# A change to a kernel

A Trainium2 kernel in raw Bass. Each change is traced through the code before it is run; then its result is given, and at the end why.

## The inputs

From the reference program:

~~~python
D_MODEL = 1024
BATCH = 1
SEQ = 256
DEPTH = 2
SB_HEADS = 8
SB_HEAD_DIM = D_MODEL // SB_HEADS
SB_WIDTH = SB_HEADS * SB_HEAD_DIM
SB_BLOCK = 128
S5_WIDTH = D_MODEL // 2
S5_GROUP = 16
S5_GROUPS = S5_WIDTH // S5_GROUP
S5_STATE = 64
S5_DT_MIN = 1e-3
S5_DT_MAX = 1e-1
EVEN_IN = 4 * SB_WIDTH + 2 * S5_WIDTH
EVEN_MIX = SB_WIDTH + S5_WIDTH
GLA_HEADS = 4
GLA_KEY = D_MODEL // 2
GLA_VAL = D_MODEL
GLA_DK = GLA_KEY // GLA_HEADS
GLA_DV = GLA_VAL // GLA_HEADS
GLA_RANK = 16
GLA_TAU = 16.0
GLA_CHUNK = 64
ODD_IN = 2 * GLA_KEY + 2 * GLA_VAL + GLA_RANK
N_EVEN = (DEPTH + 1) // 2
N_ODD = DEPTH // 2
EPS = 1e-6
ATT_PATTERNS = ((128, 1), (512, 4), (2048, 16))
N_ATT_GROUPS = 3
ATT_HEADS_PER_GROUP = 4
ATT_HEAD_DIM = 128
ATT_QKV = N_ATT_GROUPS * ATT_HEADS_PER_GROUP * ATT_HEAD_DIM
ATT_OUT = ATT_HEADS_PER_GROUP * ATT_HEAD_DIM
ATT_BLOCK = 128
RET_HEADS = 4
RET_QK_DIM = D_MODEL // RET_HEADS
RET_V_DIM = D_MODEL // RET_HEADS
RET_QK = RET_HEADS * RET_QK_DIM
def setup_inputs(seed=0):
    out = dict(first_inputs(seed))
    for name, value in second_inputs(seed + 1).items():
        if name != "x":
            out[name + "_2"] = value
    return out
def setup_inputs(seed=0):
    import zlib
    import numpy as np
    out = dict(_drawn_inputs(seed))
    spreads = {}
    factors = {'even_norm_g': 3.888,
     'sb_q_norm_g': 8.0,
     'sb_k_norm_g': 8.0,
     's5_lambda_re': 64.0,
     's5_lambda_im': 38.144,
     's5_log_dt': 39.336,
     's5_b_re': 54.432,
     's5_b_im': 55.984,
     's5_c_re': 54.288,
     's5_c_im': 53.336,
     's5_b_glu': 8.0,
     'odd_norm_g': 2.777,
     'gla_b_gate': 2.793,
     'gla_o_norm_g': 5.865,
     'norm_w_2': 8.0,
     'b_ada_2': 8.0,
     'ret_gn_w_2': 8.0,
     'final_norm_w_2': 32.703}
    for name, (base, spread) in spreads.items():
        noise = np.random.default_rng([zlib.crc32(name.encode()), seed]).standard_normal(out[name].shape)
        drawn = base * np.exp(spread * noise) if base else spread * noise
        out[name] = __import__('jax').numpy.asarray(drawn.astype(out[name].dtype))
    for name, factor in factors.items():
        out[name] = (out[name] * factor).astype(out[name].dtype)
    return out
~~~

## The kernel

This version passes the check below. Parts that the changes do not touch are left out, as marked.

~~~python
import math
from contextlib import ExitStack
import numpy as np
import concourse.bass as bass
from concourse import mybir
F32 = mybir.dt.float32
F32R = mybir.dt.float32r
I32 = mybir.dt.int32
ALU = mybir.AluOpType
ACT = mybir.ActivationFunctionType
AX = mybir.AxisListType.X
P = 128
KP = 2
NRAW, NHL = 5, 3
AHEAD = 2
# ... lines 16 to 38 left out
    def of(self, *key):
        return self.sem, self.value[key]
# ... lines 41 to 43 left out
    def wait_ge(self, sem, value):
        if self.seen.get(sem.name, 0) < value:
            self.seen[sem.name] = value
            self.eng.wait_ge(sem, value)
# ... lines 48 to 51 left out
    def mark(self, events, *key):
        events.count += 1
        assert events.value[key] == events.count, (events.sem.name, key, events.value[key], events.count)
        self.prev = (events.sem, events.count)
        return events.sem, 1
# ... lines 57 to 100 left out
UNSCALED = (1,)
def program(nc, t, out):
    ctx = ExitStack()
    with ctx:
# ... lines 105 to 108 left out
        def events(name, keys):
            return Events(sem(name), keys)
        X = sb("X", [P, 2, 1024])
        HTh, HTl = sb("HTh", [P, 8, 256], F32R), sb("HTl", [P, 8, 256], F32R)
# ... lines 113 to 117 left out
        TK = sb("TK", [P, 2, 2, 512])
        CI = sb("CI", [P, 256])
# ... lines 120 to 126 left out
        IDENT, ONES = CI[:, 0:128], CI[:, 128:256]
        HN = TK[:, :, :, :].rearrange("p a b c -> p a (b c)")
# ... lines 129 to 138 left out
            def take(self, *dims):
                n = int(np.prod(dims))
                a = AR[:, self.at:self.at + n]
                self.at += n
                assert self.at <= ARW, self.at
                if len(dims) == 2:
                    a = a.rearrange("p (a b) -> p a b", a=dims[0])
                elif len(dims) == 3:
                    a = a.rearrange("p (a b c) -> p a b c", a=dims[0], b=dims[1])
                return a
# ... lines 149 to 156 left out
        co, at = {}, 0
# ... lines 158 to 162 left out
        QT, KT = A0.take(8, 256), A0.take(8, 256)
# ... lines 164 to 175 left out
        TC, TS = A0.take(16, 64), A0.take(16, 64)
# ... lines 177 to 200 left out
        Acols, Bcols = [cols(8) for _ in range(2)], [cols(8) for _ in range(2)]
# ... lines 202 to 226 left out
        HN32 = flat(OR).rearrange("p (a b) -> p a b", a=8)
# ... lines 228 to 248 left out
        def group(name, kind, w, c0, n, ks, lhs, into, first=True, final=True):
# ... lines 250 to 268 left out
        for name, c0 in L0_ORDER:
# ... lines 270 to 277 left out
        for name, c0, n in L1_ORDER:
# ... lines 279 to 287 left out
        H0 = [len(pieces), len(pieces) + 108]
# ... lines 289 to 304 left out
        NP = len(pieces)
# ... lines 306 to 330 left out
        HI, LO = events("hi", range(NP)), events("lo", range(NP))
# ... lines 332 to 336 left out
        before = {n: ring[i - NHL] for i, n in enumerate(ring) if i >= NHL}
# ... lines 338 to 341 left out
        def w_in(n):
            w = KP * pieces[n]["n"]
            return (RAW[:, n % NRAW, 0:w],) + tuple(x[:, 0:w] for x in parts(n))
        made = {2 * n - 1: [n + AHEAD] for n in range(1, NP - AHEAD)}
# ... lines 346 to 352 stand in the diff
            return s_raw[n % NRAW], 16 * (n // NRAW + 1)
        l_x = [sem(f"l_x{i}") for i in range(2)]
        (l_cols, l_ci, l_cr, l_pos, l_br, l_tri, l_sbm, l_gm, l_res, l_wg, l_atm, l_dec, l_g0, l_g1,
         l_fw, l_cb, l_u4) = (sem(n) for n in ("l_cols l_ci l_cr l_pos l_br l_tri l_sbm l_gm l_res l_wg l_atm l_dec "
# ... lines 357 to 363 left out
        done, bank_of = {}, {}
        def side(*name):
            return side_done, done[name]
        L2, H4 = range(2), range(4)
        ROWS = events("rows", [1])
        SUMSQ = events("sumsq", [(0, 0), (0, 1)] + [(l, ti, n) for l in range(1, 5) for ti in L2 for n in L2])
        RSTD = events("rstd", [(l, ti) for l in range(5) for ti in L2 if (l, ti) != (1, 0)])
        HN_V = events("hn_v", [(l, ti) for l in (0, 2, 3) for ti in L2])
        HN_P, HN_A = events("hn_p", [(0, ti) for ti in L2]), events("hn_a", [(l, ti) for l in (2, 3) for ti in L2])
        TURNS = ([(0, ti, 2 * q + r) for q in L2 for ti in L2 for r in L2]
# ... lines 374 to 381 stand in the diff
        GA = events("gemm_act", [(n, ti) for n in ("u", "v0", "v1", "gv0", "gv1") for ti in L2]
                    + [(n, l, i, ti) for l in L2 for n, i, _ in H_ORDER if n in ("qa", "ka", "va", "vr")
                       for ti in L2])
# ... lines 385 to 390 left out
        turned = ([("sb", 0, 0), ("sb", 0, 2), ("sb", 1, 0), ("sb", 1, 2), ("glu", 0), ("glu", 2)]
# ... lines 392 to 394 left out
        YT_HI, YT_LO = events("yt_hi", turned), events("yt_lo", turned)
# ... lines 396 to 400 left out
        SB_Z = events("sb_z", [(b, h) for b in L2 for h in H4])
        SB_LN = events("sb_ln", [(b, i) for b in L2 for i in L2])
        SB_SP = events("sb_sp", [(b, i) for b in L2 for i in L2])
        SB_W = events("sb_w", [(b, h) for b in L2 for h in H4])
# ... lines 405 to 414 left out
        S5_M2 = events("s5_m2", [(q, r) for q in H4 for r in L2])
        S5_IN = events("s5_in", [(x, q) for q in H4 for x in ("a1", "a2", "c1", "c2")])
        S5_G = events("s5_g", L2)
        S5_H = events("s5_h", H4)
        S5_Y = events("s5_y", H4)
        GELU_A = events("gelu_a", [("sq", 0), ("sq", 1), ("th", 0), ("th", 1), ("hi", 0), ("hi", 1)])
        GELU_V = events("gelu_v", [("u", 0), ("u", 1), ("y", 0), ("y", 1), ("lo", 0), ("lo", 1)])
# ... lines 422 to 426 left out
        MOD = events("mod", [(0, "c"), (0, 4), (1, "c"), (0, 5), (1, 4), (1, 5)])
# ... lines 428 to 457 left out
        def tensor_program():
# ... lines 459 to 461 left out
            def take(name, freed_by, hold=False):
                count[0] += 1
                while count[0] % 4 in held:
                    count[0] += 1
                b = count[0] % 4
                if b in free:
                    pe.wait_ge(*free[b])
                free[b] = freed_by
                if hold:
                    held.add(b)
                bank_of[name] = B[b]
                return B[b]
            def told(*name):
                count[1] += 1
                done[name] = count[1]
                return side_done, 1
# ... lines 478 to 530 left out
            def split_half(n, ti):
# ... lines 532 to 542 left out
                for c in range(KP):
# ... lines 544 to 548 left out
                    else:
                        pe.wait_ge(*HT_LO.of(layer_of(p["group"]), ti, k // 2))
# ... lines 551 to 584 left out
            for n in groups:
                if n in ("o0a", "o0b", "o0d"):
                    ready[n] = lambda k: [YT_LO.of("sb", k // 4, k % 4 // 2 * 2)]
                elif n == "glu":
                    ready[n] = lambda k: [GELU_V.of("lo", k // 2)]
# ... lines 590 to 597 left out
                elif n[0] == "o2":
                    ready[n] = lambda k, l=n[1]: [YT_LO.of("mrg", l, k // 2 * 2)]
                elif n[0] == "close":
                    ready[n] = lambda k, l=n[1] - 2: [YT_LO.of("mrg", l, k // 2 * 2)]
# ... lines 602 to 629 stand in the diff
                    pe.wait_ge(*S5_P.of("dd"))
                    nc.tensor.matmul(ps[:, :], IDENT[0:32, :], DD.rearrange("p a b -> p (a b)"), start=True, stop=False,
                                     skip_group_check=True)
                    pe.wait_ge(*S5_BLOCK.of("him"))
                ps = bank_of["near",]
# ... lines 635 to 638 left out
                if part == 3:
                    ins.then_inc(*told("near"))
            def s5_turn(q):
                if q == 1:
                    held.clear()
                for r in range(2):
                    ps = take(("m2", q, r), S5_M2.of(q, r))
                    for j in range(4):
                        ins = nc.tensor.transpose(ps[:, 128 * j:128 * j + 128], H[r][:, 4 * q + j, :], IDENT)
                    ins.then_inc(*told("m2", q, r))
            def s5_in(q):
# ... lines 650 to 657 left out
                ins.then_inc(*told("s5in", q))
            def s5_out(q):
# ... lines 660 to 667 left out
                ins.then_inc(*told("s5y", q))
# ... lines 669 to 691 left out
            def sb_values(b):
# ... lines 693 to 695 left out
                for h in range(4):
# ... lines 697 to 699 left out
                    if h == 3:
                        ins.then_inc(*told("sbo", b, 0))
                    nc.tensor.matmul(ps[1][:, c], Z[:, h, 128:256], v[:, 0, :], start=True, stop=False)
                    ins = nc.tensor.matmul(ps[1][:, c], Z[:, h, 256:384], v[:, 1, :], start=False, stop=True)
                    if h == 3:
                        ins.then_inc(*told("sbo", b, 1))
# ... lines 706 to 718 left out
            def gla_rank():
# ... lines 720 to 723 left out
                ins.then_inc(*told("rt"))
            def gla_gate():
                for h2 in range(2):
# ... lines 727 to 733 left out
                    ins.then_inc(*told("la", h2))
            def gla_keys(ti):
# ... lines 736 to 739 left out
                ins.then_inc(*told("kd", ti))
            def gla_scores(ti):
# ... lines 742 to 747 left out
                ins.then_inc(*told("gs", ti))
            def gla_states(c):
                ti, pr = c // 2, slice(64 * (c % 2), 64 * (c % 2) + 64)
                for h2 in range(2):
# ... lines 752 to 758 left out
                    ins.then_inc(*told("gst", c, h2))
            def gla_values(ti, h2):
# ... lines 761 to 773 left out
                ins.then_inc(*told("go", ti, h2))
# ... lines 775 to 779 left out
            def att_scores(l, h):
# ... lines 781 to 788 left out
                ins.then_inc(*told("as", l, h))
            def att_turn(l, h):
                pe.wait_ge(*ATT_P.of(l, h, 1))
                for i in range(3):
# ... lines 793 to 796 left out
                    ins.then_inc(*told("ap", l, h, i))
            def att_values(l, h):
# ... lines 799 to 811 left out
                ins.then_inc(*told("ao", l, h))
# ... lines 813 to 817 left out
            def ret_scores(l, h):
# ... lines 819 to 826 left out
                ins.then_inc(*told("rs", l, h))
            def ret_values(l, h):
# ... lines 829 to 834 left out
                nc.tensor.matmul(ps[:, 256:512], ATD[:, 256:384], v[:, 1, :], start=False, stop=True).then_inc(
                    *told("ro", l, h))
            def ret_turn(l, c):
                ps = take(("yt", "ret", l, c), YT_LO.of("ret", l, c))
                pe.wait_ge(*RET_G.of(l, 1))
                turn_into(ps, lambda ti, j: OR[:, ti, 128 * (c + j):128 * (c + j) + 128]).then_inc(
                    *told("yt", "ret", l, c))
            def mrg_turn(l, c):
                ps = take(("yt", "mrg", l, c), YT_LO.of("mrg", l, c))
                pe.wait_ge(*MRG.of(l, c // 4, 1))
                turn_into(ps, lambda ti, j: M[:, ti, 128 * (c + j):128 * (c + j) + 128]).then_inc(
                    *told("yt", "mrg", l, c))
            for q in range(2):
                for ti in range(2):
                    norm_turn(0, ti, q)
            for time in range(2 * groups["zr"]["at"]):
# ... lines 851 to 853 left out
                if time in AT_TURN1:
                    norm_turn(1, *AT_TURN1[time])
# ... lines 856 to 870 left out
                    sb_values(AT_SB_VALUES.index(time))
                for b, c in AT_SB_TURN.get(time, ()):
                    sb_turn(b, c)
                if time == AT_GLU + 3:
# ... lines 875 to 880 stand in the diff
                if time == AT_GLA["gate"]:
                    gla_gate()
                if time in AT_GLA["keys"]:
                    gla_keys(AT_GLA["keys"].index(time))
# ... lines 885 to 889 left out
                    gla_values(*divmod(AT_GLA["values"].index(time), 2))
                if time in AT_GLA["turn"]:
                    gla_turn(AT_GLA["turn"][time])
# ... lines 893 to 898 stand in the diff
                    if time in AT_ATT["scores"]:
                        att_scores(l, AT_ATT["scores"].index(time))
                    if time in AT_ATT["turn"]:
# ... lines 902 to 917 left out
        def scalar_program():
            def copy(out_, ps, **kw):
                return nc.scalar.activation(out_, ps, ACT.Copy, **kw)
            def hi(n):
                raw, wh, _ = w_in(n)
                act.wait_ge(*raw_landed(n))
                if n in before:
                    act.wait_ge(*read(before[n]))
                copy(wh, raw).then_inc(*act.mark(HI, n))
            def yt_hi(c, *name):
                act.wait_ge(*S5_H.of(3))
                act.wait_ge(*side("yt", *name))
                copy(YTh[:, c:c + 2, :], pair(bank_of[("yt",) + name])).then_inc(*act.mark(YT_HI, *name))
            def yt_hi_scaled(dst, c, scale, *name):
                act.wait_ge(*side("yt", *name))
                ps = pair(bank_of[("yt",) + name])
                copy(dst[:, c, :], ps[:, 0, :], scale=scale(0))
                copy(dst[:, c + 1, :], ps[:, 1, :], scale=scale(1)).then_inc(*act.mark(YT_HI, *name))
            def scaled(l, ti):
                act.wait_ge(*RSTD.of(l, ti))
# ... lines 938 to 965 stand in the diff
                elif n == 1:
                    act.wait_ge(*RES_V.of(l, ti, "x", 1))
                else:
                    act.wait_ge(*RES_P.of(l, ti))
                i = 2 * n + ti
                nc.scalar.activation(TK[:, ti, n, :], X[:, ti, 512 * n:512 * n + 512], ACT.Square,
# ... lines 972 to 977 stand in the diff
                    turned(l, 0, 1)
                    square(l - 1, 0, 1)
                    hi(n0)
                    hi(n0 + 1)
                    turned(l, 1, 0)
                    turned(l, 1, 1)
                    turned(l, 0, 2)
                    turned(l, 0, 3)
                    turned(l, 1, 2)
                    turned(l, 1, 3)
# ... lines 988 to 1007 stand in the diff
                act.wait_ge(*tile(name, ti))
                events_ = TH2 if isinstance(name, tuple) else TH
                nc.scalar.activation(dst, ps, ACT.Tanh, scale=scale).then_inc(
                    *act.mark(events_, *((name if isinstance(name, tuple) else (name,)) + (ti,))))
            def bank_out(dst, ps, name, ti, **kw):
                act.wait_ge(*tile(name, ti))
                copy(dst, ps, **kw).then_inc(*act.mark(GA, *((name if isinstance(name, tuple) else (name,)) + (ti,))))
            def head_sums(name):
# ... lines 1016 to 1019 left out
                for ti in range(2):
                    act.wait_ge(*tile(name, ti))
                    for h in range(4):
                        c, k = slice(128 * h, 128 * h + 128), 8 * (i % 2) + 4 * ti + h
# ... lines 1024 to 1027 left out
                for ti in range(2):
                    act.wait_ge(*squared[ti])
                    copy(TK[:, i % 2, ti, :], gbank(name, ti)[:, :]).then_inc(*act.mark(HEAD_SQ, name, ti))
            def evac0(name):
# ... lines 1032 to 1034 left out
                for ti in range(2):
# ... lines 1036 to 1046 left out
                    elif name == "glu":
                        act.wait_ge(*tile(name, ti))
                        act.wait_ge(*GB_V.of("b"))
                        for k in range(2):
                            i = 2 * ti + k
                            ins = nc.scalar.activation(GY[:, i, :], bank_of["glu", ti][:, 256 * k:256 * k + 256], ACT.Tanh,
                                                       scale=0.5, bias=gbh[:, i:i + 1])
                        ins.then_inc(*act.mark(GLU_A, ti))
            def sb_log(b, time):
# ... lines 1056 to 1066 left out
                elif step < 4:
                    act.wait_ge(*sb_step[i])
                    nc.scalar.activation(s4[:, half[i]], s4[:, half[i]], ACT.Exp, scale=-1.0).then_inc(*act.tick())
                    sb_step[i] = act.prev
                else:
                    act.wait_ge(*sb_step[i])
                    nc.scalar.activation(s4[:, half[i]], s4[:, half[i]], ACT.Ln, bias=1.0).then_inc(
# ... lines 1074 to 1108 left out
            def s5_turned(q):
                act.wait_ge(*S5_BLOCK.of("im"))
                for r in range(2):
                    act.wait_ge(*side("m2", q, r))
                    copy(flat(M2[q][:, r, :, :]), bank_of["m2", q, r][:, :]).then_inc(*act.mark(S5_M2, q, r))
# ... lines 1114 to 1120 left out
            def gelu(time):
                y = flat(UT)
                for i in range(2):
# ... lines 1124 to 1127 left out
                    if time == AT_GELU["tanh"]:
                        act.wait_ge(*GELU_V.of("u", i))
                        nc.scalar.activation(S2[:, c], S2[:, c], ACT.Tanh, scale=math.sqrt(2 / math.pi)).then_inc(
                            *act.mark(GELU_A, "th", i))
                    if time == AT_GELU["hi"]:
                        act.wait_ge(*GELU_V.of("y", i))
                        copy(YTh[:, 8 + 2 * i:10 + 2 * i, :], UT[:, 2 * i:2 * i + 2, :]).then_inc(
                            *act.mark(GELU_A, "hi", i))
            def gla_log(step):
# ... lines 1137 to 1147 left out
                elif step == 2:
                    act.wait_ge(*act.prev)
                    nc.scalar.activation(flat(EG), flat(EG), ACT.Exp, scale=-1.0).then_inc(*act.tick())
                else:
                    act.wait_ge(*act.prev)
                    nc.scalar.activation(flat(EG), flat(EG), ACT.Ln, bias=1.0).then_inc(*act.mark(GLA_LA, "ln"))
            def gla_decays():
                act.wait_ge(*GLA_SC.of("g"))
                nc.scalar.activation(flat(EG), flat(EI), ACT.Exp, scale=1 / 16).then_inc(*act.mark(GLA_E, 1))
                act.wait_ge(*GLA_SC.of("d"))
                nc.scalar.activation(flat(ED), flat(ED), ACT.Exp, scale=1 / 16).then_inc(*act.mark(GLA_E, 2))
                nc.scalar.activation(flat(EI), flat(EI), ACT.Exp, scale=-1 / 16).then_inc(*act.mark(GLA_E, 3))
            def gla_values(ti, h2):
# ... lines 1161 to 1169 left out
                copy(O1[:, ti, 512 * h2:512 * h2 + 512], ps[:, :], scale=NR[1][:, ti:ti + 1]).then_inc(*act.mark(GLA_O, ti, h2))
                act.prev = junk
            def evac1(name):
                for ti in range(2):
                    ps = gbank(name, ti)
                    if name == "zr":
                        act.wait_ge(*tile(name, ti))
                        act.wait_ge(*ROWS.of(1))
                        copy(R16[:, ti, :], ps[:, 320:336], scale=NR[1][:, ti:ti + 1]).then_inc(*act.mark(GLA_R, ti))
# ... lines 1179 to 1185 left out
            def evac2(name):
                kind, l, i = name
                for ti in range(2):
# ... lines 1189 to 1202 left out
                    else:
# ... lines 1204 to 1210 left out
                        nc.scalar.activation(T12[:, ti, :], ps[:, :], ACT.Tanh, scale=0.5).then_inc(
# ... lines 1212 to 1218 left out
            def att_turned(l, h):
                for i in range(3):
                    act.wait_ge(*side("ap", l, h, i))
                    copy(PT[:, 384 * i:384 * i + 384], bank_of["ap", l, h, i][:, 0:384]).then_inc(
# ... lines 1223 to 1236 left out
            nc.scalar.activation(dt, co["log_dt"], ACT.Exp).then_inc(*act.mark(S5_A, "dt"))
            act.wait_ge(*S5_V.of("er"))
            nc.scalar.activation(er, er, ACT.Exp).then_inc(*act.mark(S5_A, "er"))
            for time in range(2 * groups["zr"]["at"] - 6):
                if time in ENDS:
                    evac0(ENDS[time])
                if time == 1:
                    act.wait_ge(*S5_V.of("angle"))
                    nc.scalar.activation(tmp, th, ACT.Sin, scale=0.5).then_inc(*act.mark(S5_A, "half"))
                    nc.scalar.activation(sn, th, ACT.Sin).then_inc(*act.mark(S5_A, "sin"))
                if time in AT_SB_EXP:
# ... lines 1248 to 1250 left out
                    nc.scalar.activation(z, z, ACT.Exp, scale=-1.0).then_inc(*act.mark(SB_EXP, b, i))
                if time in AT_HEAD_TURN:
                    key, c = AT_HEAD_TURN[time]
                    act.wait_ge(*side("ht", key, c))
                    dst, scale = (QT, gqs) if key[0] == "q" else (KT, co["sb_k_g"])
# ... lines 1256 to 1258 left out
                    copy(dst[:, k:k + 2, :], pair(bank_of["ht", key, c]), scale=scale).then_inc(
                        *act.mark(HEAD_T, key, c))
                for b in range(2):
                    if 0 <= time - AT_SB_LN[b] < 6:
                        sb_log(b, time)
                    if time == AT_SB_VALUES[b]:
                        for ti in range(2):
                            act.wait_ge(*side("sbo", b, ti))
                            copy(YB[b][:, ti, :], bank_of["sbo", b, ti][:, :]).then_inc(*act.mark(SB_O, b, ti))
                if time == AT_SB_VALUES[1]:
                    nc.scalar.activation(cact, co["c"], ACT.Tanh, scale=0.5).then_inc(*act.mark(CACT, "th"))
                if time == AT_CB:
                    act.wait_ge(*side("sbo", 1, 1))
                    act.wait_ge(l_cb, 16)
                    nc.scalar.activation(DOT0[:, 1, :], CB[:, :], ACT.Tanh, scale=0.5).then_inc(*act.mark(CACT, "row"))
# ... lines 1274 to 1285 left out
                if time in AT_GLU_OUT:
# ... lines 1287 to 1289 left out
                    copy(YTh[:, 8 + 2 * i:10 + 2 * i, :], GY[:, 2 * i:2 * i + 2, :]).then_inc(
# ... lines 1291 to 1294 left out
            for time in range(2 * groups["zr"]["at"], 2 * H0[0] - 6):
# ... lines 1296 to 1300 left out
                if time == AT_GLA["rank"]:
                    act.wait_ge(*side("rt"))
                    copy(RT[0:16, :], bank_of["rt",][0:16, 0:256]).then_inc(*act.mark(GLA_RT, "rt"))
# ... lines 1304 to 1307 left out
                if time in AT_GLA["keys"]:
                    ti = AT_GLA["keys"].index(time)
                    act.wait_ge(*side("kd", ti))
                    copy(KD[:, ti, :], bank_of["kd", ti][:, :]).then_inc(*act.mark(GLA_KD, ti))
# ... lines 1312 to 1323 left out
            for l in range(2):
                next_layer(2 + l)
                act.wait_ge(*GNH_V.of(l))
                for step in range(210):
# ... lines 1328 to 1330 left out
                    if l == 0 and step == AT_ANGLE["sin"]:
                        act.wait_ge(*ROT_V.of("angle"))
                        nc.scalar.activation(OR[:, 0, 256:512], OR[:, 0, 0:256], ACT.Sin, scale=0.5).then_inc(
# ... lines 1334 to 1339 left out
                    if step in AT_ATT["values"]:
                        h = AT_ATT["values"].index(step)
                        act.wait_ge(*side("ao", l, h))
                        copy(ATTB[:, :, 128 * h:128 * h + 128],
                             bank_of["ao", l, h][:, 0:256].rearrange("p (a b) -> p a b", a=2)).then_inc(
# ... lines 1345 to 1348 left out
                    if step in AT_RET["values"]:
# ... lines 1350 to 1352 left out
                        copy(OR[:, :, 256 * h:256 * h + 256], pair(bank_of["ro", l, h])).then_inc(
# ... lines 1354 to 1359 left out
                    for n in made.get(time, ()):
                        if n in held and step > 10:
                            act.wait_ge(*side("rs", l, 3))
# ... lines 1363 to 1366 left out
            def finish(ti, n):
# ... lines 1368 to 1370 left out
                copy(xs, xs, scale=NR[4][:, ti:ti + 1]).then_inc(*act.mark(FIN_A, ti, n))
# ... lines 1372 to 1380 left out
        def vector_program():
            vt, ts, stt = nc.vector.tensor_tensor, nc.vector.tensor_scalar, nc.vector.scalar_tensor_tensor
            def lo(n):
                raw, wh, wl = w_in(n)
                dve.wait_ge(*HI.of(n))
                vt(wl, raw, wh.bitcast(F32), ALU.subtract).then_inc(*dve.mark(LO, n))
# ... lines 1387 to 1397 left out
            def rstd8(y, ss, inv):
                v, i, h, z = (x[:, 0:y.shape[1]] for x in (rs_v, rs_i, rs_h, rs_z))
                ts(v, ss, inv, EPS, ALU.mult, ALU.add).then_inc(*dve.tick())
                dve.wait_ge(*dve.prev)
                ts(i.bitcast(I32), v.bitcast(I32), 1, None, ALU.logical_shift_right).then_inc(*dve.tick())
                first = dve.prev
                ts(h, v, -0.5, 0.0, ALU.mult, ALU.add).then_inc(*dve.tick())
                dve.wait_ge(*first)
                ts(y.bitcast(I32), i.bitcast(I32), -1.0, MAGIC, ALU.mult, ALU.add).then_inc(*dve.tick())
# ... lines 1407 to 1413 left out
            def rstd(l, ti):
                both = isinstance(ti, slice)
                k = ti if both else slice(ti, ti + 1)
# ... lines 1417 to 1419 left out
                if l == 0:
                    dve.wait_ge(*SUMSQ.of(0, ti))
                    ts(h, NSS[0][:, k], -0.5 * inv, -0.5 * EPS, ALU.mult, ALU.add).then_inc(*dve.tick())
                elif both:
# ... lines 1424 to 1426 left out
                    ts(h, e, -0.5 * inv, -0.5 * EPS, ALU.mult, ALU.add).then_inc(*dve.tick())
                else:
                    dve.wait_ge(*SUMSQ.of(l, ti, 0))
                    ts(e, NSS[l][:, k], -0.5 * inv, -0.5 * EPS, ALU.mult, ALU.add).then_inc(*dve.tick())
                    dve.wait_ge(*dve.prev)
                    dve.wait_ge(*SUMSQ.of(l, ti, 1))
                    ts(h, NSS[l][:, 2 + ti:3 + ti], -0.5 * inv, e, ALU.mult, ALU.add).then_inc(*dve.tick())
                dve.wait_ge(*dve.prev)
                ts(y.bitcast(I32), h.bitcast(I32), -0.5, MAGIC_H, ALU.mult, ALU.add).then_inc(*dve.tick())
# ... lines 1436 to 1446 left out
            def rows(l):
                dve.wait_ge(*RSTD.of(l, 1))
                if l == 1:
                    vt(R2, NR[1], NR[1], ALU.mult)
                ts(HR[l], NR[l], 0.5, None, ALU.mult).then_inc(*dve.mark(ROWS, l))
            def scaled(l, ti):
                dve.wait_ge(*RSTD.of(l, ti))
# ... lines 1454 to 1464 stand in the diff
                rows = slice(128 * ti, 128 * ti + 128)
                dve.wait_ge(*HT_HI.of(l, ti, r | 1 if l < 2 else r))
                if l < 2:
                    a, ps = co[("even_g", "odd_g")[l]], bank_of["nt", l, ti, r // 2]
                    for k in (2 * r, 2 * r + 1):
                        j = k % 4
                        ins = stt(HTl[:, k, rows], ps[:, 128 * j:128 * j + 128], a[:, k:k + 1],
                                  HTh[:, k, rows].bitcast(F32), ALU.mult, ALU.subtract)
                else:
                    c = slice(2 * r, 2 * r + 2)
                    ins = vt(HTl[:, c, rows], HN32[:, c, rows], HTh[:, c, rows].bitcast(F32), ALU.subtract)
                ins.then_inc(*dve.mark(HT_LO, l, ti, r))
# ... lines 1477 to 1482 stand in the diff
                    turned(l, 0, 1)
                    residual(l - 1, 1, 0)
                    lo(n0)
                    lo(n0 + 1)
                    residual(l - 1, 1, 1)
                    turned(l, 1, 0)
                    turned(l, 1, 1)
                    turned(l, 0, 2)
                    turned(l, 0, 3)
                    turned(l, 1, 2)
# ... lines 1493 to 1518 stand in the diff
                key = (name if two else (name,)) + (ti,)
                dve.wait_ge(*(TH2 if two else TH).of(*key))
                stt(dst, dst, 1.0, ps, ALU.add, ALU.mult).then_inc(*dve.mark(SILU2 if two else SILU, *key))
            def sincos(x, tmp, angle, part=None):
                if part in (None, 0):
                    ts(tmp, x, 1.0 / (2 * math.pi), RND, ALU.mult, ALU.add).then_inc(*dve.tick())
                    dve.wait_ge(*dve.prev)
                    ts(tmp, tmp, -RND, 0.0, ALU.add, ALU.add).then_inc(*dve.tick())
# ... lines 1527 to 1532 left out
                if part in (None, 2):
                    dve.wait_ge(*turns[0])
                    ts(x, x, 3.1415925, -3.1415925, ALU.min, ALU.max).then_inc(*dve.mark(angle, "angle"))
            turns = [None]
            def angle_step(i):
# ... lines 1538 to 1542 left out
                elif i == 1:
                    dve.wait_ge(*turns[0])
                    ts(x, tmp, co["theta"], None, ALU.mult).then_inc(*dve.tick())
# ... lines 1546 to 1549 left out
            def cos_of(c, tmp, half, ends, key):
# ... lines 1551 to 1553 left out
                ts(c, c, -2.0, 1.0, ALU.mult, ALU.add).then_inc(*dve.mark(ends, key))
# ... lines 1555 to 1602 left out
            def s5_factor():
                lr, li, ni = co["lam_re"], co["lam_im"], LP[:, 1, 0, :]
                dve.wait_ge(*S5_V.of("lp"))
                ts(nr, LP[:, 0, 0, :], -1.0, None, ALU.add).then_inc(*dve.tick())
# ... lines 1607 to 1673 left out
            def s5_table(v):
                m = 1 << v
                cb, sb_ = (PW[:, v + 1, k, :].unsqueeze(2).to_broadcast([P, 16, m]) for k in range(2))
                c0, s0 = TC[:, :, 0:m], TS[:, :, 0:m]
# ... lines 1678 to 1686 left out
                vt(x1, c0, cb, ALU.mult).then_inc(*dve.tick())
# ... lines 1688 to 1690 left out
                vt(y2, c0, sb_, ALU.mult).then_inc(*dve.tick())
# ... lines 1692 to 1716 left out
            def gelu(time):
                y = flat(UT)
                for i in range(2):
                    c = slice(512 * i, 512 * i + 512)
                    if time == AT_GELU["cube"]:
                        dve.wait_ge(*GELU_A.of("sq", i))
                        ts(S2[:, c], S2[:, c], 0.044715, 1.0, ALU.mult, ALU.add).then_inc(*dve.tick())
                        dve.wait_ge(*dve.prev)
                        vt(S2[:, c], S2[:, c], y[:, c], ALU.mult).then_inc(*dve.mark(GELU_V, "u", i))
                    if time == AT_GELU["y"]:
# ... lines 1727 to 1729 left out
                        ts(y[:, c], S2[:, c], 0.5, None, ALU.mult).then_inc(*dve.mark(GELU_V, "y", i))
                    if time == AT_GELU["lo"]:
                        k = slice(8 + 2 * i, 10 + 2 * i)
                        dve.wait_ge(*GELU_A.of("hi", i))
# ... lines 1734 to 1750 left out
            def sb_weights(b, h):
                dve.wait_ge(*side("sbw", b, h))
                vt(Z[:, h, :], bank_of["sbw", b, h][:, 0:384], Z[:, h, :], ALU.subtract).then_inc(*dve.mark(SB_W, b, h))
# ... lines 1754 to 1760 left out
            def dot(l, i):
# ... lines 1762 to 1767 left out
                if i == 15:
                    dve.wait_ge(*DOT.of(l, 15))
                    stt(Acols[l], Acols[l], 1.0, co[f"norm_w{l}"], ALU.add, ALU.mult).then_inc(*dve.mark(MOD, l, "c"))
            def ada_out(l, cg):
# ... lines 1772 to 1774 left out
                vt(g, bank_of["ada", l, cg][:, :], g, ALU.add).then_inc(*dve.mark(MOD, l, cg))
# ... lines 1776 to 1805 left out
            def gla_scores(ti):
# ... lines 1807 to 1809 left out
                nc.vector.copy_predicated(ST[:, ti, :], GM.bitcast(I32), bank_of["gs", ti][:, :]).then_inc(
# ... lines 1811 to 1870 left out
            def att_scores(l, h):
# ... lines 1872 to 1881 left out
                ts(NM[h], MX[h], -1.0, None, ALU.mult).then_inc(*dve.mark(ATT_NM, l, h))
# ... lines 1883 to 1892 left out
            def ret_decay(l, h):
                dve.wait_ge(*side("rs", l, h))
# ... lines 1895 to 1919 left out
            def residual(l, ti, n):
                x = X[:, ti, 512 * n:512 * n + 512]
                dve.wait_ge(*closed(l, ti, n))
                if l < 2:
                    ps = G[groups[("o0a", "o0b")[n] if l == 0 else ("o1", n)]["into"][ti]]
                    vt(x, ps[:, :], x, ALU.add).then_inc(*dve.mark(RES_V, l, ti, n))
                    return
                l -= 2
                gate, g = (GATE1 if l else GATE0), (T12, G2)[n]
                dve.wait_ge(*MOD.of(l, 5))
                dve.wait_ge(*MRG.of(l, 1, 1))
                ps = G[groups["o2", l, n]["into"][ti]]
                vt(g[:, ti, :], ps[:, :], gate[:, 512 * n:512 * n + 512], ALU.mult).then_inc(
                    *dve.mark(RES_V, 2 + l, ti, "r", n))
                if n:
                    dve.wait_ge(*RES_V.of(2 + l, ti, "r", 1))
                    vt(x, x, G2[:, ti, :], ALU.add).then_inc(*dve.mark(RES_V, 2 + l, ti, "x", 1))
# ... lines 1937 to 1946 left out
            ts(gqs, co["sb_q_g"], 128.0 ** -0.5, None, ALU.mult).then_inc(*dve.mark(GQS, "q"))
            ts(gbh, co["s5_bg"], 0.5, None, ALU.mult).then_inc(*dve.mark(GB_V, "b"))
            dve.wait_ge(*S5_A.of("dt"))
            vt(th, co["lam_im"], dt, ALU.mult).then_inc(*dve.tick())
            angle = dve.prev
            vt(er, co["lam_re"], dt, ALU.mult).then_inc(*dve.mark(S5_V, "er"))
            for time in range(2 * groups["zr"]["at"] - 6):
# ... lines 1954 to 1990 left out
                if time == AT_SB_VALUES[1]:
                    dve.wait_ge(*CACT.of("th"))
                    stt(cact, cact, 1.0, co["c"], ALU.add, ALU.mult).then_inc(*dve.tick())
                    dve.wait_ge(*dve.prev)
                    ts(cact, cact, 0.5, None, ALU.mult).then_inc(*dve.mark(CACT_V, "c"))
# ... lines 1996 to 2011 left out
            ts(go, co["gla_o_g"], 0.5, None, ALU.mult).then_inc(*dve.mark(GO, "g"))
# ... lines 2013 to 2042 left out
            for l in range(2):
                next_layer(2 + l)
                ts(GNH[l], co[f"gn{l}"], 0.5, None, ALU.mult).then_inc(*dve.mark(GNH_V, l))
# ... lines 2046 to 2108 left out
            ts(xs, xs, NR[4][:, 1:2], None, ALU.mult).then_inc(*dve.mark(FIN_V, 1, 0))
        def pool_program():
# ... lines 2111 to 2131 left out
            def s5_tables():
# ... lines 2133 to 2135 left out
                gtt(DD, IDENT[0:32, 0:32].unsqueeze(1).to_broadcast([32, 16, 32]),
                    co["s5_dk"][0:32, :].unsqueeze(2).to_broadcast([32, 16, 32]), ALU.mult).then_inc(
# ... lines 2138 to 2389 left out
    for name, re, im, turned in (("s5_b", "s5_b_re", "s5_b_im", False), ("s5_c", "s5_c_re", "s5_c_im", True)):
# ... lines 2391 to 2414 left out
~~~

## The check

Each version is built for the chip and then run in the instruction-level simulator with its race detector on. The run must end, and the outputs must be finite and agree with the reference within bounds. A version can fail by a data race, a semaphore race, a deadlock, NaN or inf, wrong values, a read of memory that it has not written, or a refusal by the build. The simulator fills memory that was never written with NaN and refuses most reads of bytes that still belong to an earlier tile.

## Change 1, to the kernel above

~~~diff
--- before.py
+++ after.py
@@ -346,7 +346,7 @@
         for l in STAND:
             c0 = groups["close", l]["at"]
             made[2 * c0 - 5], made[2 * c0 - 3] = [c0, c0 + 1], [c0 + 2, c0 + 3]
-            made[2 * c0 - 1], made[2 * c0 + 1] = [c0 + 4], [c0 + 5]
+            made[2 * c0 - 1], made[2 * c0 + 1] = [c0 + 4], []
             for i in range(1, 6):
                 made[2 * (c0 + i) + 1] = []
         def raw_landed(n):
@@ -374,8 +374,8 @@
                  + [(1, ti, 2 * q + r) for q in L2 for ti in L2 for r in L2]
                  + [(l, ti, r) for l in (2, 3) for ti in L2 for r in H4])
         HT_HI, HT_LO = events("ht_hi", TURNS), events("ht_lo", TURNS)
-        HN_B, HN_D = (events(f"hn_{e}", [(l, ti, r) for l in (2, 3) for ti in L2 for r in rs])
-                      for e, rs in (("b", (0, 1)), ("d", (2, 3))))
+        HN_B = events("hn_b", [(l, ti, r) for l in (2, 3) for ti in L2 for r in H4 if ti or r])
+        HN_D = events("hn_d", [(l, ti, r) for l in (2, 3) for ti in L2 for r in H4])
         RES_V = events("res_v", [(l, ti, n) for l in L2 for ti in L2 for n in L2]
                        + [(l, ti, x, n) for l in (2, 3) for ti in L2 for x, n in (("r", 0), ("r", 1), ("x", 1))])
         RES_P = events("res_p", [(l, ti) for l in (2, 3) for ti in L2])
@@ -602,28 +602,33 @@
                 else:
                     ready[n] = lambda k, l=layer_of(n): [HT_LO.of(l, 1, k // 2)]
             def norm_turn(l, ti, q):
-                ps = take(("nt", l, ti, q), (HT_LO if l < 2 else HN_D if q else HN_B).of(l, ti, 2 * q + 1))
+                ps = take(("nt", l, ti, q), HT_LO.of(l, ti, 2 * q + 1))
                 pe.wait_ge(l_ci, 16)
                 if l in UNSCALED:
                     pe.wait_ge(*(RES_V.of(l - 1, ti, q) if l else (l_x[ti], 16)))
                 else:
-                    pe.wait_ge(*((HN_A if l else HN_P) if q else HN_V).of(l, ti))
+                    pe.wait_ge(*(HN_P if q else HN_V).of(l, ti))
                 for j in range(4):
                     c = 512 * q + 128 * j
                     ins = nc.tensor.transpose(ps[:, 128 * j:128 * j + 128], (X if l in UNSCALED else HN)[:, ti, c:c + 128],
                                               IDENT)
                 ins.then_inc(*told("nt", l, ti, q))
+            def hybrid_turn(l, ti):
+                for q in range(2):
+                    pe.wait_ge(*(HN_A if q else HN_V).of(l, ti))
+                    for j in range(2):
+                        ps = take(("nt", l, ti, q, j), HT_HI.of(l, ti, 2 * q + 1))
+                        for i in range(2):
+                            c = 512 * q + 256 * i + 128 * j
+                            ins = nc.tensor.transpose(ps[:, 128 * i:128 * i + 128], HN[:, ti, c:c + 128], IDENT)
+                        ins.then_inc(*told("nt", l, ti, q, j))
             def open_layer(l, first):
-                if l not in UNSCALED:
-                    for q in range(2):
-                        norm_turn(l, 0, q)
                 for i in range(2 * OPEN[l]):
                     half(first + i)
                     if l in UNSCALED and i == 0:
                         norm_turn(l, 1, 1)
-                    if l not in UNSCALED and i == 3:
-                        for q in range(2):
-                            norm_turn(l, 1, q)
+                    if l not in UNSCALED and i == 2:
+                        hybrid_turn(l, 1)
             def s5_near(part):
                 if part == 0:
                     ps = take(("near",), S5_NEAR.of("k"), hold=True)
@@ -875,6 +880,8 @@
                     held.clear()
             open_layer(1, 2 * groups["zr"]["at"])
             for time in range(2 * groups["zr"]["at"] + 2 * OPEN[1], 2 * H0[0]):
+                if time == 2 * H0[0] - 1:
+                    hybrid_turn(2, 0)
                 half(time)
                 if time == AT_GLA["rank"]:
                     gla_rank()
@@ -893,6 +900,8 @@
             for l in range(2):
                 open_layer(2 + l, 2 * H0[l])
                 for time in range(2 * OPEN[2 + l], 216):
+                    if l == 0 and time == 215:
+                        hybrid_turn(3, 0)
                     half(2 * H0[l] + time)
                     if time in AT_ADA_SUM[l]:
                         ada_sum(l, AT_ADA_SUM[l][time])
@@ -938,28 +947,28 @@
                 copy(HN[:, ti, 512:1024], X[:, ti, 512:1024], scale=NR[l][:, ti:ti + 1]).then_inc(
                     *act.mark(HN_A, l, ti))
             def turned(l, ti, r):
-                ps = bank_of["nt", l, ti, r // 2]
                 rows = slice(128 * ti, 128 * ti + 128)
-                if l > 1 and r > 1:
-                    act.wait_ge(*HN_D.of(l, ti, r))
-                else:
+                if l < 2:
+                    ps = bank_of["nt", l, ti, r // 2]
                     act.wait_ge(*side("nt", l, ti, r // 2))
                     for k in (2 * r, 2 * r + 1):
                         j = k % 4
-                        if l < 2:
-                            ins = copy(HTh[:, k, rows], ps[:, 128 * j:128 * j + 128],
-                                       scale=co[("even_g", "odd_g")[l]][:, k:k + 1])
-                        else:
-                            act.wait_ge(*MOD.of(l - 2, "c"))
-                            ins = nc.scalar.activation(HN32[:, k, rows], ps[:, 128 * j:128 * j + 128], ACT.Identity,
-                                                       scale=Acols[l - 2][:, k:k + 1], bias=Bcols[l - 2][:, k:k + 1])
-                    if l > 1:
-                        ins.then_inc(*act.mark(HN_B, l, ti, r))
-                        act.wait_ge(*HN_B.of(l, ti, r))
-                if l > 1:
-                    c = slice(2 * r, 2 * r + 2)
-                    ins = copy(HTh[:, c, rows], HN32[:, c, rows])
-                ins.then_inc(*act.mark(HT_HI, l, ti, r))
+                        ins = copy(HTh[:, k, rows], ps[:, 128 * j:128 * j + 128],
+                                   scale=co[("even_g", "odd_g")[l]][:, k:k + 1])
+                    ins.then_inc(*act.mark(HT_HI, l, ti, r))
+                    return
+                c = slice(2 * r, 2 * r + 2)
+                act.wait_ge(*HN_D.of(l, ti, r))
+                if ti or r:
+                    act.wait_ge(*HN_B.of(l, ti, r))
+                copy(HTh[:, c, rows], HN32[:, c, rows]).then_inc(*act.mark(HT_HI, l, ti, r))
+            def affine(l, ti, r):
+                k, c = 2 * r, 128 * (r % 2)
+                act.wait_ge(*side("nt", l, ti, r // 2, 0))
+                act.wait_ge(*MOD.of(l - 2, "c"))
+                nc.scalar.activation(HN32[:, k, 128 * ti:128 * ti + 128],
+                                     bank_of["nt", l, ti, r // 2, 0][:, c:c + 128], ACT.Identity, scale=Acols[l - 2][:, k:k + 1],
+                                     bias=Bcols[l - 2][:, k:k + 1]).then_inc(*act.mark(HN_B, l, ti, r))
             def square(l, ti, n):
                 if l < 2:
                     act.wait_ge(*RES_V.of(l, ti, n))
@@ -972,6 +981,9 @@
                                      accum_out=NSS[l + 1][:, i:i + 1]).then_inc(*act.mark(SUMSQ, l + 1, ti, n))
             def next_layer(l):
                 n0 = (0, 54, H0[0], H0[1])[l]
+                if l not in UNSCALED:
+                    hi(n0 + 1)
+                    hi(n0 + 2)
                 square(l - 1, 0, 0)
                 if l in UNSCALED:
                     turned(l, 0, 0)
@@ -988,20 +1000,23 @@
                     hi(n0 + 2)
                     return
                 square(l - 1, 0, 1)
-                hi(n0 + 2)
+                hi(n0 + 3)
                 scaled(l, 0)
+                if l == 2:
+                    square(l - 1, 1, 0)
                 turned(l, 0, 0)
-                if l < 3:
-                    square(l - 1, 1, 0)
-                turned(l, 0, 1)
-                turned(l, 0, 2)
-                turned(l, 0, 3)
                 if l == 3:
                     square(l - 1, 1, 0)
+                affine(l, 0, 1)
+                turned(l, 0, 1)
+                affine(l, 0, 2)
+                turned(l, 0, 2)
                 square(l - 1, 1, 1)
-                hi(n0 + 3)
+                affine(l, 0, 3)
+                turned(l, 0, 3)
                 scaled(l, 1)
                 for r in range(4):
+                    affine(l, 1, r)
                     turned(l, 1, r)
                 hi(n0 + 4)
             def silu_half(name, dst, ps, ti, scale=0.5):
@@ -1454,11 +1469,11 @@
                 ts(HN[:, ti, 0:512], X[:, ti, 0:512], NR[l][:, ti:ti + 1], None, ALU.mult).then_inc(
                     *dve.mark(HN_V, l, ti))
             def affine(l, ti, r):
-                dve.wait_ge(*side("nt", l, ti, r // 2))
+                dve.wait_ge(*side("nt", l, ti, r // 2, 1))
                 dve.wait_ge(*MOD.of(l - 2, "c"))
-                for k in (2 * r, 2 * r + 1):
-                    c = 128 * (k % 4)
-                    ins = ts(HN32[:, k, 128 * ti:128 * ti + 128], bank_of["nt", l, ti, 1][:, c:c + 128],
+                c = 128 * (r % 2)
+                for k in (2 * r + 1,) if ti or r else (0, 1):
+                    ins = ts(HN32[:, k, 128 * ti:128 * ti + 128], bank_of["nt", l, ti, r // 2, k % 2][:, c:c + 128],
                              Acols[l - 2][:, k:k + 1], Bcols[l - 2][:, k:k + 1], ALU.mult, ALU.add)
                 ins.then_inc(*dve.mark(HN_D, l, ti, r))
             def turned(l, ti, r):
@@ -1477,6 +1492,8 @@
             def next_layer(l):
                 n0 = (0, 54, H0[0], H0[1])[l]
                 residual(l - 1, 0, 0)
+                if l not in UNSCALED:
+                    lo(n0 + 1)
                 residual(l - 1, 0, 1)
                 if l in UNSCALED:
                     turned(l, 0, 0)
@@ -1493,26 +1510,24 @@
                     turned(l, 1, 3)
                     lo(n0 + 2)
                     return
+                lo(n0 + 2)
                 rstd(l, 0)
                 scaled(l, 0)
                 residual(l - 1, 1, 0)
-                residual(l - 1, 1, 1)
+                for r in range(3):
+                    affine(l, 0, r)
                 turned(l, 0, 0)
-                affine(l, 0, 2)
                 affine(l, 0, 3)
                 turned(l, 0, 1)
-                lo(n0 + 2)
+                residual(l - 1, 1, 1)
                 turned(l, 0, 2)
-                turned(l, 0, 3)
+                lo(n0 + 3)
                 rstd(l, 1)
                 scaled(l, 1)
-                lo(n0 + 3)
-                turned(l, 1, 0)
-                affine(l, 1, 2)
-                turned(l, 1, 1)
-                affine(l, 1, 3)
-                turned(l, 1, 2)
-                turned(l, 1, 3)
+                turned(l, 0, 3)
+                for r in range(4):
+                    affine(l, 1, r)
+                    turned(l, 1, r)
                 lo(n0 + 4)
             def silu(name, dst, ps, ti):
                 two = isinstance(name, tuple)
~~~

### Trace

1. The diff, hunk by hunk.
- `made[2*c0+1]` loses `c0 + 5`.
- `HN_B` now has keys (l,ti,r) except (l,0,0); `HN_D` has all eight per layer.
- PE: `norm_turn` becomes l<2 only. The new `hybrid_turn` fills four banks ("nt",l,ti,q,j), two 128-column transposes each. `open_layer` calls it for ti=1 after half i==2.
- PE: `hybrid_turn(2, 0)` goes before half 2*H0[0]-1, and `hybrid_turn(3, 0)` before step 215.
- ACT: `turned` splits by l; the new `affine` writes even k of HN32; `next_layer` moves `hi` and `square`.
- DVE: `affine` does odd k (and k=0 at ti=r=0); `next_layer` moves `lo`, `residual` and `turned`.

2. Is piece c0+5 still made exactly once? `made = {2 * n - 1: [n + AHEAD] ...}` puts c0+4..c0+8 by default at times 2c0+3..2c0+11, which are the five entries cleared by `made[2 * (c0 + i) + 1] = []`. Old `next_layer` made n0+2, n0+3 and n0+4, so n0 = c0+4. The ACT loops end at 2*H0[0]-6 and step 210, so their last time is 2n0-7 = 2c0+1, the old place of n0+1. New ACT order is hi n0+1, n0+2, n0+3, n0+4, following n0 from 2c0-1. DVE does lo n0+1, n0+2, n0+3, n0+4. The assert in `mark` therefore sees rising numbers. The contents of `STAND` are left out; the loop ends fit both layer ends.

3. Do the other event lists match their marks?
- HN_B: ACT runs affine (0,1),(0,2),(0,3),(1,0..3), the key order.
- HN_D: DVE runs (0,0),(0,1),(0,2), then (0,3), then (1,0..3). Matches.
- HT_HI: turned (0,0)..(0,3),(1,0)..(1,3) on ACT. HT_LO runs in the same order on DVE.
- SUMSQ: (0,0),(0,1),(1,0),(1,1), both for l==2 and for l==3.

No assertion fires from these.

4. Bank contents. In `c = 512 * q + 256 * i + 128 * j` the transposed tile is k = 4q+2i+j. Readers use r = 2q+i, bank (r//2, k%2) and column `128 * (r % 2)`. For k=5: r=2, bank (1,1), column 0, and PE wrote c=640 there with q=1, i=0, j=1, so 640/128 = 5. For k=6: r=3, bank (1,0), column 128, c=768. Last, k=7: bank (1,1), column 128, c=896. All eight agree. Each bank holds 256 fp32, within 2 KiB.

5. Can ACT and DVE read one bank together? The Trainium skill (PSUM) says any two engines on one bank and quadrant at once raise an error, reads included. ACT reads j=0 banks and DVE reads j=1 banks, with one exception: DVE takes k=0 from bank (0,0) at ti=r=0. ACT's first read of that bank is `affine(l, 0, 1)`, which stands after `turned(l, 0, 0)`. That one waits on `HN_D.of(l, 0, 0)`, incremented by the k=1 instruction, the later of the two on DVE's strict FIFO. At ti=1, k is 2r+1 only, so there is no sharing. The exception is fenced.

6. DVE waits only on j=1 of "nt". Is j=0 finished? PE tells j=0 before j=1 on one rising `side_done`, and matmuls complete in program order, so it is.

7. Does the freeing event cover both readers? `take(..., HT_HI.of(l, ti, 2*q+1))`. That HT_HI is marked after `turned` waits HN_D and HN_B of r=2q+1, the last reader of either bank of q on each engine. So PE cannot overwrite early. The four ti=1 takes wait on HT_HI (l,0,1) and (l,0,3), both issued on ACT before `scaled(l, 1)`, which the turn needs anyway.

8. HN32 and HTh. The two engines write different k blocks. ACT's copy waits for both events, (l,0,0) for HN_D alone because DVE wrote both blocks. DVE's `turned` waits HT_HI before reading HN32, which covers even its own earlier writes; that matters because a same-engine read-after-write is not safe by order.

9. HN aliases TK. `square(l-1,1,0)` writes TK[:,1,0,:] while PE reads HN ti=0, a different half. HN[:,1] is written by DVE after RSTD(l,1), which waits SUMSQ of both halves, and by ACT after its own wait on RSTD. Ordered.

10. Is there a cycle among ACT, DVE and PE around the early turn? `hybrid_turn(2, 0)` needs HN_V and HN_A (2,0). Before `scaled(2,0)` ACT has hi n0+1, n0+2, n0+3 and squares of (1,0,0),(1,0,1). DVE has residual(1,0,0), lo n0+1, residual(1,0,1), lo n0+2. The residuals need ti=0 closed before half 2n0-1. The order of halves within the close is left out; pieces c0..c0+3 are all prepared ahead, which fits ti=0 first.

11. Could a `hi` wait on a piece still unread when PE sits in the early turn? `hi` waits `read(before[n])`, with a ring of three. If n0+3 waited on n0, that would be a cycle. In the passing code hi(n0+3) already preceded `scaled(l, 1)`, while reading n0 for ti=1 needs HT_LO (l,1,·), which comes after that scaling. So it does not wait on n0. It could still wait on c0+3, last read in half 2n0-1, which now follows the turn; that would be a deadlock. The lines building `ring` and the held pieces are left out, so it cannot be closed; no printed line shows such an edge.

12. The rest of the opening, l=2. ACT `square(1,1,0)` waits residual(1,1,0), which DVE issues before its affines. That needs ti=1 closed only for n=0; the last ti=1 half comes after the turn, and PE reaches it because the turn's takes do not wait for this layer's readers. ACT turned(0,0) then needs HN_D(0,0), next on DVE. DVE turned(0,0) and (0,1) follow ACT. DVE residual(1,1) then feeds square(1,1,1), which stands after turned(0,2), itself needing only HN_D(0,2), already issued. DVE turned(0,2), lo n0+3 and rstd(l,1) follow; ACT `scaled(l, 1)` waits last, after turned(0,3), whose HN_D(0,3) came earlier. PE halves 0 to 2 need HT_LO r=0..2 at most, then ti=1 turns. For l=3, square(2,1,0) moves behind turned(0,0), with no new loop.

13. New overlap with half 2n0-1: HTh rows 0:128 and HN32 are written while it may still run. A ti=1 half would read columns 128:256 at most if its left operand lay in HTh. Whether OR shares bytes with layer 1's operands is not printed.

14. Weighing: marks, banks, frees and waits that are printed all close. The riskiest new access is DVE's k=0 read of bank (0,0), closed by ACT's `act.wait_ge(*HN_D.of(l, ti, r))` in turned(l,0,0). The residue is a possible hang through the unseen ring. Forecast: the version should pass; if it fails, deadlock is the likeliest way.

Verdict before the run: it passes the check (chance of passing: 74 in 100).

### Result

The version passed the check.

## Why change 1 passed

A near version failed with a data race:

~~~text
PsumBankConflict: PSUM bank conflict (core 0): Activation READ(B3) and the earlier DVE READ(B3) both use PSUM bank 7, partitions 0-31, and nothing orders them: the earlier instruction is DVE instruction #473 and engine Activation is only synchronized with DVE instructions through #472.
[cut]
~~~

From that version to this one (the hunks that bear on the fault; 5 others are left out):

~~~diff
--- before.py
+++ after.py
@@ -614,4 +614,13 @@
                                               IDENT)
                 ins.then_inc(*told("nt", l, ti, q))
+            def hybrid_turn(l, ti):
+                for q in range(2):
+                    pe.wait_ge(*(HN_A if q else HN_V).of(l, ti))
+                    for j in range(2):
+                        ps = take(("nt", l, ti, q, j), HT_HI.of(l, ti, 2 * q + 1))
+                        for i in range(2):
+                            c = 512 * q + 256 * i + 128 * j
+                            ins = nc.tensor.transpose(ps[:, 128 * i:128 * i + 128], HN[:, ti, c:c + 128], IDENT)
+                        ins.then_inc(*told("nt", l, ti, q, j))
             def open_layer(l, first):
                 for i in range(2 * OPEN[l]):
@@ -958,9 +964,9 @@
                 copy(HTh[:, c, rows], HN32[:, c, rows]).then_inc(*act.mark(HT_HI, l, ti, r))
             def affine(l, ti, r):
-                k, j = 2 * r, 2 * r % 4
-                act.wait_ge(*side("nt", l, ti, r // 2))
+                k, c = 2 * r, 128 * (r % 2)
+                act.wait_ge(*side("nt", l, ti, r // 2, 0))
                 act.wait_ge(*MOD.of(l - 2, "c"))
-                nc.scalar.activation(HN32[:, k, 128 * ti:128 * ti + 128], bank_of["nt", l, ti, r // 2][:, 128 * j:128 * j + 128],
-                                     ACT.Identity, scale=Acols[l - 2][:, k:k + 1],
+                nc.scalar.activation(HN32[:, k, 128 * ti:128 * ti + 128],
+                                     bank_of["nt", l, ti, r // 2, 0][:, c:c + 128], ACT.Identity, scale=Acols[l - 2][:, k:k + 1],
                                      bias=Bcols[l - 2][:, k:k + 1]).then_inc(*act.mark(HN_B, l, ti, r))
             def square(l, ti, n):
@@ -1464,9 +1470,9 @@
                     *dve.mark(HN_V, l, ti))
             def affine(l, ti, r):
-                dve.wait_ge(*side("nt", l, ti, r // 2))
+                dve.wait_ge(*side("nt", l, ti, r // 2, 1))
                 dve.wait_ge(*MOD.of(l - 2, "c"))
+                c = 128 * (r % 2)
                 for k in (2 * r + 1,) if ti or r else (0, 1):
-                    c = 128 * (k % 4)
-                    ins = ts(HN32[:, k, 128 * ti:128 * ti + 128], bank_of["nt", l, ti, r // 2][:, c:c + 128],
+                    ins = ts(HN32[:, k, 128 * ti:128 * ti + 128], bank_of["nt", l, ti, r // 2, k % 2][:, c:c + 128],
                              Acols[l - 2][:, k:k + 1], Bcols[l - 2][:, k:k + 1], ALU.mult, ALU.add)
                 ins.then_inc(*dve.mark(HN_D, l, ti, r))
~~~

The near version broke in PSUM. In the new opening two engines evacuate one transposed tile: Activation's `affine` takes even `k`, DVE's takes odd `k`, and nothing orders those two reads. The version avoids the clash by placement. `hybrid_turn` gives each parity its own bank through `take(("nt", l, ti, q, j), ...)`, Activation reads `bank_of["nt", l, ti, r // 2, 0]`, and DVE reads `[..., k % 2]`, which is 1 for every odd `k`.

The one exception is DVE's `k=0` at `ti=r=0`. Activation's `turned(l, 0, 0)` waits for `HN_D` of that step before `affine(l, 0, 1)` reads the same bank.

The near version kept both parities in one bank, `bank_of["nt", l, ti, r // 2]`, and separated them only by columns. Its message reports both engines reading B3, PSUM bank 7, unordered. The message does not name the lines; likely they are the two `affine` reads, with #472 the awaited first step and #473 the next one.

The rule, from the PSUM page and the message alike, is that two engines on one bank and quadrant must be ordered, reads included. On a chip: not run.

The trace in hindsight. Step 5 decided it, with step 4's bank and column mapping; the cause is the real one.

Step 12 is false in "itself needing only HN_D(0,2)": `turned(l, 0, 2)` also waits on `HN_B` of that step because `r` is 2. Activation's own `affine(l, 0, 2)`, issued just before, supplies it, so the conclusion stands.

Steps 2, 10, 11, 12 and 13 leaned on left-out lines: the contents of `STAND`, the half order, the ring with its held pieces, and whether OR shares bytes. The pass shows that, in the simulator, step 11's possible hang did not occur and step 13's overlap raised no race.

To carry over. When a change splits the evacuation of one PSUM tile between Activation and DVE, check that unordered reads fall in different banks rather than different columns, and that each exception is fenced by a wait.
